# A change to a kernel

A Trainium2 kernel in Tile. Each change is traced through the code before it is run; then its result is given, and at the end why.

## The inputs

From the reference program:

~~~python
D_MODEL = 1024
BATCH = 1
SEQ = 256
DEPTH = 2
HEAD_DIM = 64
BLOCK = 128
A_GROUPS = ((128, 1), (512, 4), (2048, 16))
A_HEADS = 12
A_W = A_HEADS * HEAD_DIM
B_Q_HEADS = 16
B_KV_HEADS = 2
B_WINDOW = 128
B_QW = B_Q_HEADS * HEAD_DIM
B_KVW = B_KV_HEADS * HEAD_DIM
C_HEADS = 8
C_KEY_DIM = 64
C_VAL_DIM = 128
C_CHUNK = 128
C_QK = C_HEADS * C_KEY_DIM
C_V = C_HEADS * C_VAL_DIM
N_BRANCH = 3
D_FF = 2816
ROPE_THETA = 10000.0
LN_EPS = 1e-5
ALPHA = (2.0 * DEPTH) ** 0.25
BETA = (8.0 * DEPTH) ** -0.25
IN_SPLITS = (A_W, A_W, A_W, A_W, A_W, A_W, A_W, A_W, A_W, B_QW, B_KVW, B_KVW, C_QK, C_QK, C_V, C_V, N_BRANCH * D_MODEL)
V_COLS = (2, 5, 8, 11, 14)
IN_COLS = sum(IN_SPLITS)
kernel_name = 'hybrid_dilated_swa_retention_macaron_deepnorm'
_drawn_inputs = setup_inputs
def setup_inputs(seed: int = 0) -> dict:
    key = jax.random.key(seed)
    ks = jax.random.split(key, 20)
    f32 = jnp.float32
    def nrm(k, shape, scale):
        return jax.random.normal(k, shape, f32) * scale
    x = jax.random.normal(ks[0], (BATCH, SEQ, D_MODEL), f32)
    offsets = jax.random.randint(ks[1], (BATCH, 1), 0, 4096, dtype=jnp.int32)
    positions = (jnp.arange(SEQ, dtype=jnp.int32)[None, :] + offsets).astype(jnp.int32)
    col_scale = jnp.concatenate([jnp.full((n,), BETA if i in V_COLS else 1.0, f32) for i, n in enumerate(IN_SPLITS)])
    w_in = nrm(ks[2], (DEPTH, D_MODEL, IN_COLS), D_MODEL ** -0.5) * col_scale
    gate_bias = nrm(ks[3], (DEPTH, N_BRANCH * D_MODEL), 0.02)
    attn_sinks = nrm(ks[4], (DEPTH, B_Q_HEADS), 0.5)
    w_proj_a = nrm(ks[5], (DEPTH, A_W, D_MODEL), BETA * A_W ** -0.5)
    w_proj_b = nrm(ks[6], (DEPTH, B_QW, D_MODEL), BETA * B_QW ** -0.5)
    w_proj_c = nrm(ks[7], (DEPTH, C_V, D_MODEL), BETA * C_V ** -0.5)
    w_out = nrm(ks[8], (DEPTH, D_MODEL, D_MODEL), BETA * D_MODEL ** -0.5)
    ffn1_up = nrm(ks[9], (DEPTH, D_MODEL, 2 * D_FF), D_MODEL ** -0.5)
    ffn1_down = nrm(ks[10], (DEPTH, D_FF, D_MODEL), BETA * D_FF ** -0.5)
    ffn2_up = nrm(ks[11], (DEPTH, D_MODEL, 2 * D_FF), D_MODEL ** -0.5)
    ffn2_down = nrm(ks[12], (DEPTH, D_FF, D_MODEL), BETA * D_FF ** -0.5)
    ln1_g = 1.0 + nrm(ks[13], (DEPTH, D_MODEL), 0.02)
    ln1_b = nrm(ks[14], (DEPTH, D_MODEL), 0.02)
    ln2_g = 1.0 + nrm(ks[15], (DEPTH, D_MODEL), 0.02)
    ln2_b = nrm(ks[16], (DEPTH, D_MODEL), 0.02)
    ln3_g = 1.0 + nrm(ks[17], (DEPTH, D_MODEL), 0.02)
    ln3_b = nrm(ks[18], (DEPTH, D_MODEL), 0.02)
    return {'x': x, 'positions': positions, 'w_in': w_in, 'gate_bias': gate_bias, 'attn_sinks': attn_sinks,
            'w_proj_a': w_proj_a, 'w_proj_b': w_proj_b, 'w_proj_c': w_proj_c, 'w_out': w_out,
            'ffn1_up': ffn1_up, 'ffn1_down': ffn1_down, 'ffn2_up': ffn2_up, 'ffn2_down': ffn2_down,
            'ln1_g': ln1_g, 'ln1_b': ln1_b, 'ln2_g': ln2_g, 'ln2_b': ln2_b, 'ln3_g': ln3_g, 'ln3_b': ln3_b}
def setup_inputs(seed=0):
    import zlib
    import numpy as np
    out = dict(_drawn_inputs(seed))
    spreads = {}
    factors = {'gate_bias': 64.0, 'attn_sinks': 25.19, 'w_proj_a': 4.295, 'w_proj_b': 4.003}
    for name, (base, spread) in spreads.items():
        noise = np.random.default_rng([zlib.crc32(name.encode()), seed]).standard_normal(out[name].shape)
        drawn = base * np.exp(spread * noise) if base else spread * noise
        out[name] = __import__('jax').numpy.asarray(drawn.astype(out[name].dtype))
    for name, factor in factors.items():
        out[name] = (out[name] * factor).astype(out[name].dtype)
    return out
~~~

## The kernel

This version passes the check below. Parts that the changes do not touch are left out, as marked.

~~~python
import math
from collections import deque
from contextlib import ExitStack
import numpy as np
import concourse.bass as bass
import concourse.tile as tile
from concourse import mybir
F32 = mybir.dt.float32
F32R = mybir.dt.float32r
BF16 = mybir.dt.bfloat16
I32 = mybir.dt.int32
AF = mybir.ActivationFunctionType
OP = mybir.AluOpType
PS = bass.MemoryType.PSUM
S, D, DEPTH, DFF = 256, 1024, 2, 2816
# ... lines 16 to 20 left out
OFF_QB = 9 * AW
OFF_KB = OFF_QB + 1024
OFF_CQ = OFF_KB + 256
OFF_CK = OFF_CQ + 512
# ... lines 25 to 32 stand in the diff
    return np.concatenate([np.arange(256 * j, 256 * j + 256), DFF + np.arange(256 * j, 256 * j + 256)])
def a_cols(part, s):
    return part * AW + 256 * s + np.arange(256)
def roped(cols):
    return cols.reshape(-1, 64)[:, HEAD_ORDER].reshape(-1)
def mixer_chunks():
    out = []
    for n in range(2):
        out.append(("cv", n, OFF_CV + 512 * n + np.arange(512)))
    out.append(("cq", 0, roped(OFF_CQ + np.arange(512))))
    out.append(("ck", 0, roped(OFF_CK + np.arange(512))))
# ... lines 44 to 58 stand in the diff
    return ([(0, r)] if r else []) + [(k, 4) for k in range(r, kt, 4)]
def plan():
    out = []
    std = lambda n: 512 * n + np.arange(512)
    def ffn(w):
        for j in range(11):
            out.append((w + "_up", "up", j, up_cols(j), 8))
        for n in range(2):
            out.append((w + "_down", "down", n, std(n), 22))
    ffn("ffn1")
    for kind, arg, cols in mixer_chunks():
        out.append(("w_in", kind, arg, cols, 8))
    gate = lambda b, n: out.append(("w_in", "gate", (b, n), OFF_G + 1024 * b + std(n), 8))
# ... lines 72 to 74 left out
    for n in range(2):
        gate(1, n)
    for b, w, kt in ((2, "w_proj_c", 8), (0, "w_proj_a", 6)):
        for n in range(2):
            gate(b, n)
            proj(b, n, w, kt)
    for n in range(2):
        out.append(("w_out", "out", n, std(n), 8))
    ffn("ffn2")
    return out
def unit_order():
    p = plan()
    units = [(c, k, n) for c, (_, _, _, _, kt) in enumerate(p) for k, n in k_groups(kt)]
# ... lines 88 to 97 stand in the diff
    h = np.arange(HC, dtype=f)
    lg = np.log1p(-np.exp2(f(-5.0) - h))
    i = np.arange(256, dtype=f)
    rel = i[None, :] - np.arange(128, dtype=f)[:, None]
    t = np.exp(lg[:, None, None] * np.maximum(rel, f(0.0)))
    t = np.where(rel >= 0, t, f(0.0)) * f(0.125)
    return np.ascontiguousarray(t.transpose(1, 0, 2)).astype(f)
class Kernel:
    PREP = 3
    STAGE = 3
    SLABS = 8
    def __init__(self, ctx, tc, a):
# ... lines 110 to 112 left out
        self.per = pool("per", bufs=1)
        self.wst = pool("wst", bufs=self.STAGE)
        self.whl = pool("whl", bufs=4)
        self.sml = pool("sml", bufs=4)
        self.acc = pool("acc", bufs=4, space=PS)
        self.pt = pool("pt", bufs=1, space=PS)
# ... lines 119 to 130 stand in the diff
        for g in gens:
            try:
                next(g)
                alive.append(g)
            except StopIteration:
                pass
        return alive
    def tick(self, half):
# ... lines 139 to 150 stand in the diff
    def busy(self):
        return self.waiting or self.fresh or self.pairs or self.tasks[0] or self.tasks[1]
    def drain(self):
        while self.busy():
            self.tick(0)
            self.tick(1)
    def build_units(self):
        self.chunks, self.units = [], []
        off = 0
        for l in range(DEPTH):
            p, us = unit_order()
            base = len(self.chunks)
            for c, (w, kind, arg, cols, kt) in enumerate(p):
# ... lines 164 to 168 left out
        for c, k, n, _ in self.units:
# ... lines 170 to 174 left out
    def dma_until(self, u):
        while self.dma_next <= min(u, len(self.units) - 1):
            _, _, n, off = self.units[self.dma_next]
            t = self.wst.tile([128, 4, 512], F32, name="ws")
# ... lines 179 to 183 left out
    def dma_early(self, v, k):
        _, _, n, off = self.units[v]
        if k == 0:
            self.staged[v] = self.wst.tile([128, 4, 512], F32, name="ws")
# ... lines 188 to 207 left out
    def lo_until(self, u):
        self.hi_until(u)
        while self.lo_next <= min(u, len(self.units) - 1):
# ... lines 211 to 214 left out
            self.nc.vector.tensor_tensor(wl[:, :n], ws[:, :n], wh[:, :n].bitcast(F32), op=OP.subtract)
            self.lo_next += 1
            self.dma_until(v + self.STAGE)
    def mm_unit(self, u, t, mid=None, tick=False):
        nc = self.nc
        c, k0, n, _ = self.units[u]
        ch = self.chunks[c]
        if ch["ps"][t] is None:
            ch["ps"][t] = self.acc.tile([128, 512], F32, name="acc")
# ... lines 224 to 235 stand in the diff
        for i, (c0, c1, f) in enumerate(parts):
            for k in range(n):
                if mid and k == n // 2:
                    mid()
                pairs = f(k0 + k, wh[:, k], wl[:, k])
                for j, (a, b) in enumerate(pairs):
                    first = k0 + k == 0 and i == 0 and j == 0
                    last = ch["left"][t] == 0 and k == n - 1 and j == 2
                    nc.tensor.matmul(ps[:, c0:c1], a, b, start=first, stop=last, skip_group_check=len(parts) > 1)
# ... lines 245 to 249 left out
    def parts(self, ch, t):
        kind = ch["kind"]
        def pairs(k):
            if kind == "down":
                return self.hT[0][:, k], self.hT[1][:, k]
            if kind in ("proj", "out"):
                hi, lo = (self.mT if kind == "out" else self.yT[ch["arg"][0]])[k // 4]
                return hi[:, k % 4], lo[:, k % 4]
            return self.xT[0][:, k], self.xT[1][:, k]
        def tokens(i, order, c0=0, c1=512):
            def f(k, wh, wl):
                h, l = (order(v, i) for v in pairs(k))
                return (l, wh[:, c0:c1]), (h, wl[:, c0:c1]), (h, wh[:, c0:c1])
            return f
        def channels(b):
            def f(k, wh, wl):
                h, l = pairs(k)
                c = slice(128 * b, 128 * b + 128)
# ... lines 268 to 281 stand in the diff
        self.ident = self.per.tile([128, 128], F32, name="ident")
        load = lambda t, n: nc.sync.dma_start(self.x[t][:, 512 * n:512 * n + 512],
                                              a["x"][128 * t:128 * t + 128, 512 * n:512 * n + 512])
        nc.scalar.dma_start(self.ident, a["ident"])
# ... lines 286 to 291 left out
        load(1, 1)
        for v in (1, 2):
            for k in range(4):
# ... lines 295 to 301 stand in the diff
        self.cos = self.per.tile([128, 256], F32, name="cos")
        self.sin = self.per.tile([128, 256], F32, name="sin")
        self.gbias = self.per.tile([128, DEPTH, 3, 8], F32, name="gbias")
        self.st = [self.per.tile([128, 2, 6], F32, name=f"st{t}") for t in range(2)]
    def warm_up(self, n):
        if n == 6:
            self.zero = self.fp.tile([128, 512], BF16, name="zero")
            self.nc.vector.memset(self.zero, 0.0)
            self.warm = self.p1.tile([128, 512], F32, name="S", bufs=2)
        for _ in range(n):
            self.nc.tensor.matmul(self.warm, self.zero[:, :128], self.zero, start=True, stop=True)
    def late_setup(self):
        nc, a, p = self.nc, self.a, self.fp
        sk, ps = a["attn_sinks"], a["pos"]
        pos = p.tile([128, 256], I32, name="pos")
        freq = p.tile([128, 2], F32, name="freq")
        for _ in range(4):
# ... lines 319 to 323 left out
        q.dma_start(self.sink, bass.AP(tensor=sk.tensor, offset=sk.offset, ap=[[0, 128], [HB, DEPTH], [1, HB]]))
        q.dma_start(self.mask, a["mask"])
        for _ in range(6):
# ... lines 327 to 345 left out
        nc.scalar.activation(self.sin, ang, AF.Sin, scale=freq[:, 1:2])
# ... lines 347 to 359 left out
        self.nc.vector.tensor_tensor(lo, ps, hi.bitcast(F32), op=OP.subtract)
    def x_transposes(self, t, js=(0, 1)):
        nc = self.nc
        for j in js:
# ... lines 364 to 368 left out
            sl = lambda v: v[:, 4 * j:4 * j + 4, 128 * t:128 * t + 128]
# ... lines 370 to 373 left out
        nc.vector.scalar_tensor_tensor(xs, xs, scale, ps, op0=OP.mult, op1=OP.add)
        nc.vector.bn_stats(self.st[t][:, n], xs)
    def norm(self, t, eps):
# ... lines 377 to 382 left out
        for n in range(2):
            sl = slice(512 * n, 512 * n + 512)
# ... lines 385 to 407 left out
        ps = self.pt.tile([128, 2, 256], F32, name="T")
# ... lines 409 to 418 left out
    def rope(self, dst, ps):
        nc = self.nc
        n = ps.shape[1]
        t1, t2 = (self.mp.tile([128, 2, 256], F32, name="rt", bufs=3)[:, :n] for _ in range(2))
        trig = lambda v: v[:, None, :].to_broadcast([128, n, 256])
        nc.vector.stream_shuffle(t2, ps, SWAP)
        nc.vector.tensor_tensor(t1, ps, trig(self.cos), op=OP.mult)
        nc.vector.tensor_tensor(t2, t2, trig(self.sin), op=OP.mult)
        dst(t1, t2)
    def roped(self, half, ps, slab, order="nat"):
        dst = slab[:, 2 * half:2 * half + 2]
        ps = ps.rearrange("p (b t) -> p b t", b=2)
        def add(t1, t2):
            if order == "nat":
# ... lines 433 to 491 stand in the diff
    def vb_task(self, vT):
        nc = self.nc
        ps = self.pt.tile([128, 2, 128], F32, name="T")
        for t in range(2):
# ... lines 496 to 691 stand in the diff
        self.roped(t, ps, self.cqk[0])
    def done_ck(self, ch, t, ps):
        if t == 0:
            self.cqk[1] = self.new_slab()
        self.roped(t, ps, self.cqk[1])
        if t == 1:
            for p in range(HC // 2):
                self.queue(self.c_pair(p), "two")
            self.dec = []
            for i in range(2):
                d = self.new_slab()
                self.nc.gpsimd.dma_start(d, self.a["decay"][:, 4 * i:4 * i + 4])
                self.dec.append(d)
    def done_cg(self, ch, t, ps):
        nc, n = self.nc, ch["arg"]
        assert self.c_done >= 4 * n + 4
        z = self.mp.tile([128, 512], F32, name="rt", bufs=3)
        nc.scalar.activation(z, ps, AF.Silu)
        y = self.y[2][:, t, 512 * n:512 * n + 512]
# ... lines 711 to 724 stand in the diff
        Sp = self.two_S()
        Q, K = ([x[64 * e:64 * e + 64, p] for e in range(2)] for x in self.cqk)
        for e in range(2):
# ... lines 728 to 749 stand in the diff
        nc.scalar.activation(r, U, AF.Copy)
        yield
        for i in range(4):
            nc.vector.bn_stats(st[:, i], r[:, i // 2, i % 2])
            nc.vector.bn_aggr(mv[:, i], st[:, i:i + 1])
        rs = self.sml.tile([128, 4], F32, name="crs", bufs=2)
        nc.vector.tensor_scalar(rs, mv[:, :, 1], EPS, None, op0=OP.add)
        nc.gpsimd.tensor_tensor(rs, rs, self.nhalf, op=OP.pow)
        yield
        for i in range(4):
            nc.vector.tensor_scalar(r[:, i // 2, i % 2], r[:, i // 2, i % 2], mv[:, i, 0:1], rs[:, i:i + 1],
                                    op0=OP.subtract, op1=OP.mult)
        self.c_done = 2 * p + 2
        yield
    def pair(self):
        return tuple(self.mp.tile([128, 4, 256], F32R, name="slab", bufs=self.SLABS) for _ in range(2))
    def queue_yT(self, br, nb):
        self.yT[br] = {}
        for half in range(2):
            self.tasks[half].append(self.yT_task(br, range(2 * half, nb, 4)))
    def yT_task(self, br, blocks):
        nc = self.nc
# ... lines 772 to 785 stand in the diff
    def done_gate(self, ch, t, ps):
        nc, (br, n) = self.nc, ch["arg"]
        g = self.mp.tile([128, 512], F32, name="rt", bufs=3)
        self.gate[n, t] = g
        for i in range(2):
            sl = slice(256 * i, 256 * i + 256)
            b = 4 * n + 2 * t + i
            nc.scalar.activation(g[:, sl], ps[:, sl], AF.Sigmoid, bias=self.gbias[:, ch["layer"], br, b:b + 1])
        if br == 1:
            m = self.m[:, 2 * n + t]
            nc.vector.tensor_tensor(m, m, g, op=OP.mult)
# ... lines 797 to 803 stand in the diff
            return
        g = self.gate[n, t]
        nc.vector.tensor_tensor(g, ps, g, op=OP.mult)
        nc.vector.tensor_tensor(m, m, g, op=OP.add)
        if br == 0:
            if t == 0:
                self.mT.append(self.pair())
            hi, lo = self.mT[n]
            self.split(hi[:, 2 * t:2 * t + 2], lo[:, 2 * t:2 * t + 2], m.rearrange("p (b t) -> p b t", b=2))
            if n == 1 and t == 1:
                self.load_gain(self.nc.gpsimd, 2, ch["layer"], [self.mp.tile([128, 1024], F32, name="slab", bufs=self.SLABS)
                                                for _ in range(2)])
    def done_out(self, ch, t, ps):
        n = ch["arg"]
# ... lines 818 to 820 left out
    def open_phase(self, kind, l):
        es = ExitStack()
        if kind == "ffn":
            self.fp = es.enter_context(self.tc.tile_pool(name="ffn", bufs=1, reuse_waits="tile"))
            self.hT = [self.fp.tile([128, 22, 256], F32R, name=f"hT{i}") for i in range(2)]
# ... lines 826 to 833 stand in the diff
        self.build_units()
        self.setup()
        W = 3
        which = {"ffn1": 1, "mix": 2, "ffn2": 3}
        phases = []
        for u, (c, _, _, _) in enumerate(self.units):
            ph = (self.chunks[c]["layer"], self.phase_name(c))
            if not phases or phases[-1][0] != ph:
                phases.append([ph, u, u])
            phases[-1][2] = u + 1
        for i, ((l, name), s, e) in enumerate(phases):
            es = self.open_phase("mix" if name == "mix" else "ffn", l)
            if i == 0:
                first = s + 1
# ... lines 848 to 858 left out
            else:
                first = s + W
# ... lines 861 to 875 left out
            self.drain()
# ... lines 877 to 888 left out
        for t in range(2):
            for n in range(2):
                sl = slice(512 * n, 512 * n + 512)
# ... lines 892 to 900 left out
def host_arrays(inputs):
# ... lines 902 to 904 left out
    for l in range(DEPTH):
        p, us = unit_order()
        mats = {g: get({"ffn1_up": "ffn1_up", "ffn1_down": "ffn1_down"}.get(g, g))[l] for g in {c[0] for c in p}}
        for c, k, n in us:
            g, _, _, cols, _ = p[c]
# ... lines 910 to 942 left out
~~~

## The check

Each version is built for the chip and then run in the instruction-level simulator with its race detector on. The run must end, and the outputs must be finite and agree with the reference within bounds. A version can fail by a data race, a semaphore race, a deadlock, NaN or inf, wrong values, a read of memory that it has not written, or a refusal by the build. The simulator fills memory that was never written with NaN and refuses most reads of bytes that still belong to an earlier tile. Tile gives a tile its slot at its first write; tiles of one tag take their slots in the order in which the code first writes them, while other ready work may be reordered; a deadlock over slots is found when the kernel is built. The race detector takes semaphore waits and drains, with what follows from them, as order. Queue order serves between TensorE's matmuls and transposes, except in the row-tile case below; on another engine it does not order a compute instruction's write after an earlier compute instruction's read, whatever the distance. It also counts as data races, when nothing orders them, two engines on one PSUM bank and 32-partition quadrant, reads included; two matmuls from different row tiles of one tiling mode into one bank and quadrant; and two Pool instructions in which different Q7 cores both read or both write the same 16 partitions, the cores being counted from each operand's start partition. A wait on an engine's compute instruction covers its earlier compute instructions. Most reads of SBUF or PSUM bytes last written under another tensor's name are refused, padding included.

## Change 1, to the kernel above

~~~diff
--- before.py
+++ after.py
@@ -25,8 +25,7 @@
 OFF_CV = OFF_CK + 512
 OFF_CG = OFF_CV + 1024
 OFF_G = OFF_CG + 1024
-PI_ORDER = np.concatenate([np.arange(0, S, 2), np.arange(1, S, 2)])
-NEAR_ORDER = np.concatenate([128 * t + np.arange(c, 128, 2) for t in range(2) for c in range(2)])
+NEAR_ORDER = np.concatenate([np.arange(r, 128, 4) for r in range(4)])
 HEAD_ORDER = np.array([16 * (n // 32) + n % 16 + 32 * (n % 32 // 16) for n in range(64)])
 SWAP = [i ^ 16 for i in range(32)]
 def up_cols(j):
@@ -44,15 +43,15 @@
     for n in range(2):
         out.append(("bq", n, roped(OFF_QB + 512 * n + np.arange(512))))
     aqk = lambda s, g: out.append(("aqk", (s, g), np.concatenate([roped(a_cols(3 * g, s)), roped(a_cols(3 * g + 1, s))])))
-    out.append(("bkv", 0, np.concatenate([roped(OFF_KB + np.arange(128)), OFF_KB + 128 + np.arange(128), a_cols(8, 0)])))
+    out.append(("bkv", 0, np.concatenate([roped(OFF_KB + np.arange(128)), OFF_KB + 128 + np.arange(128), a_cols(2, 0)])))
     for n in range(2):
         out.append(("cg", n, OFF_CG + 512 * n + np.arange(512)))
     for s in range(3):
         for g in range(3):
             aqk(s, g)
-        out.append(("av12", s, np.concatenate([a_cols(2, s), a_cols(5, s)])))
         if s == 1:
-            out.append(("av3", 1, np.concatenate([a_cols(8, 1), a_cols(8, 2)])))
+            out.append(("av0", 0, np.concatenate([a_cols(2, 1), a_cols(2, 2)])))
+        out.append(("avf", s, np.concatenate([a_cols(5, s), a_cols(8, s)])))
     return out
 def k_groups(kt):
     r = kt % 4
@@ -88,10 +87,10 @@
     return p, units
 def masks():
     i = np.arange(256)
-    near = 128 + NEAR_ORDER[:128, None] - i
-    far = PI_ORDER[:128, None] - PI_ORDER[:128]
+    near = 128 + NEAR_ORDER[:, None] - i
+    far = np.arange(128)[:, None] % 64 - i[:64]
     d = i[128:, None] - i
-    ok = [(near >= 0) & (near <= 128), (far >= 0) & (far % 4 == 0), (far >= 0) & (far % 16 == 0), (d >= 0) & (d <= 127)]
+    ok = [(near >= 0) & (near <= 128), far >= 0, (far >= 0) & (far % 4 == 0), (d >= 0) & (d <= 127)]
     return np.ascontiguousarray(np.where(np.concatenate(ok, axis=1), 0.0, NEG).astype(np.float32))
 def decay():
     f = np.float32
@@ -119,12 +118,11 @@
         self.p1 = pool("p1", bufs=1, space=PS)
         self.tasks, self.fresh = [[], []], []
         self.pairs = []
-        self.one = -2
         self.waiting = deque()
         self.now = 0
     def start(self, gen):
         self.fresh.append(gen)
-    def queue(self, gen, kind="one"):
+    def queue(self, gen, kind):
         self.waiting.append((self.now + 2, gen, kind))
     def step(self, gens):
         alive = []
@@ -139,12 +137,10 @@
         self.pairs = self.step(self.pairs)
         alive = self.step(self.tasks[half])
         kind = self.waiting and self.waiting[0][0] <= self.now and self.waiting[0][2]
-        if kind == "one" or kind and half == 1 and self.now >= self.one + 2:
+        if kind == "quad" and not self.pairs or kind and kind != "quad" and half == 1:
             g = self.waiting.popleft()[1]
             next(g)
-            (self.pairs if kind == "pair" else alive).append(g)
-            if kind == "one":
-                self.one = self.now
+            (alive if kind == "two" else self.pairs).append(g)
         self.tasks[half] = alive + self.fresh
         self.fresh = []
         self.now += 1
@@ -224,12 +220,13 @@
         ps = ch["ps"][t]
         wh, wl = self.ready[u]
         if k0 == 0 and t == 0:
-            if ch["kind"] == "av12" and ch["arg"] == 2:
+            if ch["kind"] == "avf" and ch["arg"] == 2:
+                assert self.b_done == 4
                 self.queue_yT(1, 8)
             elif ch["kind"] == "gate" and ch["arg"] == (2, 0):
-                self.drain()
                 self.queue_yT(2, 8)
             elif ch["kind"] == "gate" and ch["arg"] == (0, 0):
+                self.drain()
                 self.queue_yT(0, 6)
         ch["left"][t] -= 1
         parts = self.parts(ch, t)
@@ -268,14 +265,11 @@
                 return (wl[:, c], h), (wh[:, c], l), (wh[:, c], h)
             return f
         nat = lambda v, i: v[:, 128 * i:128 * i + 128]
-        par = lambda v, i: v.rearrange("p (a c) -> p c a", c=2)[:, i]
         if kind in ("cq", "ck", "bq", "aqk", "gate", "proj") or kind == "up" and ch["arg"] > 1 or kind == "bkv" and t == 0:
             return [(256 * b, 256 * b + 256, channels(2 * t + b)) for b in range(2)]
-        if kind == "av12":
-            return [(0, 256, tokens(t, nat, 0, 256)), (256, 512, tokens(t, par, 256, 512))]
         if kind == "bkv":
-            return [(256 * i, 256 * i + 256, tokens(i, par, 256)) for i in range(2)]
-        return [(0, 512, tokens(t, par if kind == "av3" else nat))]
+            return [(256 * i, 256 * i + 256, tokens(i, nat, 256)) for i in range(2)]
+        return [(0, 512, tokens(t, nat))]
     def setup(self):
         nc, a = self.nc, self.a
         self.x = [self.per.tile([128, 1024], F32, name=f"x{t}") for t in range(2)]
@@ -295,7 +289,7 @@
                 self.dma_early(v, k)
         self.dma_until(self.STAGE - 1)
         self.xT = [self.per.tile([128, 8, 256], F32R, name=f"xT{i}") for i in range(2)]
-        self.mask = self.per.tile([128, 768], F32, name="mask")
+        self.mask = self.per.tile([128, 640], F32, name="mask")
         self.sink = self.per.tile([128, DEPTH, HB], F32, name="sink")
         self.nhalf = self.per.tile([128, 4], F32, name="nhalf")
         nc.vector.memset(self.nhalf, -0.5)
@@ -433,59 +427,54 @@
                 self.nc.vector.tensor_tensor(dst, t1, t2, op=OP.add)
                 return
             for b in range(2):
-                if order == "par":
-                    v = lambda x: x[:, b].rearrange("p (a c) -> p c a", c=2)
-                    d = dst[:, b].rearrange("p (c a) -> p c a", c=2)
+                if order == "quad":
+                    v = lambda x: x[:, b].rearrange("p (a c) -> p c a", c=4)
+                    d = dst[:, b].rearrange("p (c a) -> p c a", c=4)
                 else:
-                    v = lambda x: x[:, b].rearrange("p (t a c) -> p t c a", t=2, c=2)
-                    d = dst[:, b].rearrange("p (t c a) -> p t c a", t=2, c=2)
+                    v = lambda x: x[:, b].rearrange("p (t a c) -> p t c a", t=2, c=4)
+                    d = dst[:, b].rearrange("p (t c a) -> p t c a", t=2, c=4)
                 self.nc.vector.tensor_tensor(d, v(t1), v(t2), op=OP.add)
         self.rope(add, ps)
-    def split_heads(self, r, hi, lo):
-        nc = self.nc
-        own = (slice(0, 64), slice(64, 128))
-        to = lambda e, i: (own[e] if i == 0 else own[1 - e],) if hi is lo else own
-        head = lambda v, p, e: v.rearrange("p (b e) t -> p e b t", e=2)[p, e]
-        for e in range(2):
-            for p in to(e, 0):
-                nc.scalar.activation(head(hi, p, e), r[own[e]], AF.Copy)
-        yield
-        for e in range(2):
-            for p in to(e, 1):
-                nc.vector.tensor_tensor(head(lo, p, e), r[own[e]], head(hi, own[e], e).bitcast(F32), op=OP.subtract)
-        yield
     def new_slab(self):
         return self.mp.tile([128, 4, 256], F32, name="slab", bufs=self.SLABS)
-    def new_y(self):
-        return self.mp.tile([128, 2, 1024], F32, name="y", bufs=3)
+    def new_y(self, form="p (t c) -> p t c", n=2):
+        d = dict(zip("bt" if n == 8 else "tc", (n, 2048 // n)))
+        return self.mp.tile([128, 2048], F32, name="y", bufs=3).rearrange(form, **d)
     def done_aqk(self, ch, t, ps):
         s, g = ch["arg"]
         if t == 0:
             self.aqk[s, g] = self.new_slab()
-        self.roped(t, ps, self.aqk[s, g], "par" if g else "nat" if t else "near")
-    def va(self, s):
-        if s not in self.av:
-            self.av[s] = self.mp.tile([128, 3, 2, 256], F32, name="va", bufs=2)
-        return self.av[s]
-    def done_av12(self, ch, t, ps):
-        s = ch["arg"]
-        self.nc.scalar.activation(self.va(s)[:, 0:2, t], ps.rearrange("p (g c) -> p g c", g=2), AF.Copy)
-        if t == 1 and s != 1:
-            self.queue_a(s)
-    def done_av3(self, ch, t, ps):
-        for s in (1, 2):
-            self.nc.scalar.activation(self.va(s)[:, 2, t], ps[:, 256 * s - 256:256 * s], AF.Copy)
+        self.roped(t, ps, self.aqk[s, g], "quad" if g else "nat" if t else "near")
+    def done_av0(self, ch, t, ps):
+        if t == 0:
+            self.vn = self.mp.tile([128, 2, 2, 256], F32, name="vn")
+        self.nc.scalar.activation(self.vn[:, :, t], ps.rearrange("p (s c) -> p s c", s=2), AF.Copy)
+    def done_avf(self, ch, t, ps):
+        nc, s = self.nc, ch["arg"]
+        if t == 0:
+            self.vf[s] = self.mp.tile([128, 4, 256], F32, name="va", bufs=2)
+            self.stage = self.new_slab().rearrange("p (t g) c -> p t g c", t=2)
+        nc.scalar.activation(self.stage[:, t], ps.rearrange("p (g c) -> p g c", g=2), AF.Copy)
+        for r in range(4):
+            for g in range(2):
+                p0 = 64 * g + 32 * t
+                nc.gpsimd.dma_start(self.vf[s][p0:p0 + 32, r], self.stage[r::4, t, g])
         if t == 1:
-            self.queue_a(1)
+            self.queue(self.a_quad(s), "quad")
     def done_bkv(self, ch, t, ps):
         nc = self.nc
         if t == 1:
-            self.y[0] = self.new_y()
-            nc.scalar.activation(self.y[0][:, :, 768:], ps.rearrange("p (t c) -> p t c", t=2), AF.Copy)
+            self.y[0] = self.new_y("p (b t) -> p b t", 8)
+            nc.scalar.activation(self.y[0][:, 6:8], ps.rearrange("p (t c) -> p t c", t=2), AF.Copy)
             return
-        self.kb = tuple(self.mp.tile([128, 2, 256], F32R, name=f"kb{i}") for i in range(2))
-        self.vb = self.mp.tile([128, 2, 128], F32, name="vb", bufs=1)
-        self.rope_split(ps[:, None, :256], *self.kb)
+        self.kb = self.mp.tile([128, 2, 256], F32, name="kb")
+        self.vb = self.mp.tile([128, 2, 128], F32, name="vb")
+        def add(t1, t2):
+            for n in range(2):
+                r = slice(64 * n, 64 * n + 64)
+                for e in range(2):
+                    nc.vector.tensor_tensor(self.kb[64 * e:64 * e + 64, n], t1[r, 0], t2[r, 0], op=OP.add)
+        self.rope(add, ps[:, None, :256])
         vT = self.mp.tile([128, 512], F32, name="rt", bufs=3)
         nc.scalar.activation(vT[:, :256], ps[:, 256:], AF.Copy)
         self.start(self.vb_task(vT))
@@ -496,196 +485,193 @@
             nc.tensor.transpose(ps[:, t], vT[:, 128 * t:128 * t + 128], self.ident)
         nc.scalar.activation(self.vb, ps, AF.Copy)
         yield
-    def queue_a(self, s):
-        for item in (self.near_pair, self.far_pair):
-            for b in range(2):
-                self.queue(item(s, b), "pair")
-    def at(self):
-        return self.mp.tile([128, 512], F32, name="at", bufs=4)
-    def transpose_p(self, P, n):
-        nc = self.nc
-        ps = self.pt.tile([128, 512], F32, name="T")
-        for i in range(n):
-            nc.tensor.transpose(ps[:, 128 * i:128 * i + 128], P[:, 128 * i:128 * i + 128], self.ident)
-        nc.scalar.activation(P[:, :128 * n], ps[:, :128 * n], AF.Copy)
-    def softmax(self, P, Sp, cols, masks, nm, den):
-        nc = self.nc
-        mx = self.sml.tile([128, 2], F32, name="mx")
-        for t in range(2):
-            nc.vector.tensor_tensor_reduce(out=P[:, cols[t]], in0=Sp[:, cols[t]], in1=masks[t], op0=OP.add, op1=OP.max,
-                                           scale=1.0, scalar=-3e38, accum_out=mx[:, t:t + 1])
-        nc.vector.tensor_scalar(nm, mx, -0.125, None, op0=OP.mult)
-        for t in range(2):
-            nc.scalar.activation(P[:, cols[t]], P[:, cols[t]], AF.Exp, bias=nm[:, t:t + 1], scale=0.125, accum_out=den[:, t:t + 1])
+    def probs(self, spare=False):
+        p = self.far_probs() if spare else self.mp.tile([128, 768], F32, name="an", bufs=2)
+        return p[:, :768].rearrange("p (e k) -> p e k", e=2)
+    def far_probs(self):
+        return self.mp.tile([128, 1024], F32, name="af")
     def two_S(self):
         return [self.p1.tile([128, 512], F32, name="S", bufs=2) for _ in range(2)]
-    def near_pair(self, s, b):
-        nc = self.nc
-        if b == 0:
-            self.a_near[s] = self.sml.tile([128, 2, 2, 4], F32, name="near", bufs=2)
-            self.a_stat[s] = self.sml.tile([128, 2, 2, 2, 4], F32, name="stat", bufs=2)
-        near, stat = self.a_near[s], self.a_stat[s]
-        own = (slice(0, 64), slice(64, 128))
-        k = self.aqk[s, 0]
+    def transpose_p(self, P, lo, hi, spare=False):
+        nc = self.nc
+        ps = self.p1.tile([128, 512], F32, name="S", bufs=2) if spare else self.pt.tile([128, 512], F32, name="T")
+        for i in range(lo, hi):
+            nc.tensor.transpose(ps[:, 128 * (i - lo):128 * (i - lo) + 128], P[:, 128 * i:128 * i + 128], self.ident)
+        nc.scalar.activation(P[:, 128 * lo:128 * hi], ps[:, :128 * (hi - lo)], AF.Copy)
+    def pair_scores(self, q, k):
         Sp = self.two_S()
         for t in range(2):
-            for e, r in enumerate(own):
-                nc.tensor.matmul(Sp[e][:, 128 * t:128 + 256 * t], k[r, b, 128 * t:128 * t + 128],
-                                 k[r, 2 + b, :128 * t + 128], start=True, stop=True)
-        P = []
+            for e in range(2):
+                r = slice(64 * e, 64 * e + 64)
+                self.nc.tensor.matmul(Sp[e][:, 128 * t:128 + 256 * t], q[r, 128 * t:128 * t + 128],
+                                      k[r, :128 * t + 128], start=True, stop=True)
+        return Sp
+    def masked(self, P, Sp, mask, mx):
+        self.nc.vector.tensor_tensor_reduce(out=P, in0=Sp, in1=mask, op0=OP.add, op1=OP.max, scale=1.0, scalar=-3e38,
+                                            accum_out=mx)
+    def exp(self, P, nm, den):
+        self.nc.scalar.activation(P, P, AF.Exp, bias=nm, scale=0.125, accum_out=den)
+    TILES = (slice(0, 128), slice(128, 384))
+    def near_scores(self, s, b, stat):
+        nc = self.nc
+        k = self.aqk[s, 0]
+        Sp = self.pair_scores(k[:, b], k[:, 2 + b])
+        P = self.probs()
+        mx = self.sml.tile([128, 2, 2], F32, name="mx")
         for e in range(2):
-            P.append(self.at())
-            h = 2 * b + e
-            self.softmax(P[e], Sp[e], (slice(0, 128), slice(128, 384)), (self.mask[:, 128:256], self.mask[:, 0:256]),
-                         near[:, 0, :, h], near[:, 1, :, h])
-        yield
-        yield
-        self.transpose_p(P[0], 3)
-        yield
-        self.transpose_p(P[1], 3)
-        if b == 1:
             for t in range(2):
-                for c in range(2):
-                    nc.vector.tensor_copy(stat[own[t], :, 0, c], near[own[c], :, t])
-        yield
-        if b == 0:
-            self.a_u[s] = self.p1.tile([128, 2, 4, 64], F32, name="U")
-        U = self.a_u[s]
-        for e in range(2):
-            h = 2 * b + e
-            v = self.av[s][:, 0, :, 64 * h:64 * h + 64]
-            nc.tensor.matmul(U[:, 0, h], P[e][:, 0:128], v[:, 0], start=True, stop=True)
-            nc.tensor.matmul(U[:, 1, h], P[e][:, 128:256], v[:, 0], start=True, stop=False)
-            nc.tensor.matmul(U[:, 1, h], P[e][:, 256:384], v[:, 1], start=False, stop=True)
-            if h == 3:
-                for t in range(2):
-                    for c in range(2):
-                        nc.scalar.activation(self.y[0][own[t], c, 256 * s:256 * s + 256].rearrange("p (h d) -> p h d", d=64),
-                                             U[own[c], t], AF.Copy)
-        yield
-    def far_pair(self, s, b):
-        nc = self.nc
-        stat = self.a_stat[s]
-        own = (slice(0, 64), slice(64, 128))
-        Sp = self.two_S()
-        for t in range(2):
-            tq = slice(128 * t, 128 * t + 128)
-            for g in (1, 2):
-                k = self.aqk[s, g]
-                for e, r in enumerate(own):
-                    nc.tensor.matmul(Sp[e][:, 256 * t + 128 * g - 128:256 * t + 128 * g], k[r, b, tq], k[r, 2 + b, tq],
-                                     start=True, stop=True)
-        P = []
-        for e in range(2):
-            P.append(self.at())
-            h = 2 * b + e
-            self.softmax(P[e], Sp[e], (slice(0, 256), slice(256, 512)), (self.mask[:, 256:512],) * 2,
-                         stat[:, 0, 1, :, h], stat[:, 1, 1, :, h])
-        yield
-        yield
-        self.transpose_p(P[0], 4)
-        yield
-        self.transpose_p(P[1], 4)
-        if b == 1:
-            top = self.sml.tile([128, 2, 4], F32, name="top", bufs=2)
-            f = self.a_f = self.sml.tile([128, 2, 2, 4], F32, name="f", bufs=2)
-            w = self.sml.tile([128, 2, 2, 4], F32, name="w", bufs=2)
-            nc.vector.tensor_tensor(top, stat[:, 0, 0], stat[:, 0, 1], op=OP.min)
-            for g in range(2):
-                nc.vector.tensor_tensor(f[:, g], top, stat[:, 0, g], op=OP.subtract)
-            nc.scalar.activation(f, f, AF.Exp)
-            nc.vector.tensor_tensor(w, f, stat[:, 1], op=OP.mult)
-            nc.vector.tensor_tensor(top, w[:, 0], w[:, 1], op=OP.add)
-            nc.vector.reciprocal(top, top)
-            for g in range(2):
-                nc.vector.tensor_tensor(f[:, g], f[:, g], top, op=OP.mult)
-        yield
-        if b == 0:
-            self.a_u[s] = self.p1.tile([128, 2, 4, 64], F32, name="U")
-        U = self.a_u[s]
+                self.masked(P[:, e, self.TILES[t]], Sp[e][:, self.TILES[t]], self.mask[:, 128 - 128 * t:256], mx[:, t, e:e + 1])
+        nc.vector.tensor_scalar(stat[:, 0, :, 2 * b:2 * b + 2], mx, -0.125, None, op0=OP.mult)
         for e in range(2):
             h = 2 * b + e
             for t in range(2):
-                for g in (1, 2):
-                    if s == 0 and g == 2:
-                        v = self.y[0][:, t, 768 + 64 * h:832 + 64 * h]
-                    else:
-                        v = self.av[s][:, g, t, 64 * h:64 * h + 64]
-                    i = 2 * t + g - 1
-                    nc.tensor.matmul(U[:, t, h], P[e][:, 128 * i:128 * i + 128], v, start=g == 1, stop=g == 2)
-            if h == 3:
-                z = self.mp.tile([128, 512], F32, name="rt", bufs=3)
+                self.exp(P[:, e, self.TILES[t]], stat[:, 0, t, h:h + 1], stat[:, 1, t, h:h + 1])
+        return P
+    def far_scores(self, s, stat):
+        nc = self.nc
+        Sp = self.two_S()
+        for b in range(2):
+            for rp in range(2):
+                for g in range(2):
+                    k = self.aqk[s, g + 1]
+                    c0 = 256 * b + 128 * rp + 64 * g
+                    for e in range(2):
+                        for c in range(2):
+                            r = slice(64 * e, 64 * e + 64)
+                            tq = slice(64 * (2 * rp + c), 64 * (2 * rp + c) + 64)
+                            nc.tensor.matmul(Sp[e][64 * c:64 * c + 64, c0:c0 + 64], k[r, b, tq], k[r, 2 + b, tq],
+                                             start=True, stop=True)
+        P = self.far_probs()
+        mx = self.sml.tile([128, 2, 4], F32, name="fx")
+        for b in range(2):
+            for e in range(2):
+                h = 2 * b + e
+                for rp in range(2):
+                    c0 = 256 * b + 128 * rp
+                    self.masked(P[:, 256 * h + 128 * rp:256 * h + 128 * rp + 128], Sp[e][:, c0:c0 + 128],
+                                self.mask[:, 256:384], mx[:, rp, h:h + 1])
+        nc.vector.tensor_scalar(stat[:, 0], mx, -0.125, None, op0=OP.mult)
+        for h in range(4):
+            for rp in range(2):
+                self.exp(P[:, 256 * h + 128 * rp:256 * h + 128 * rp + 128], stat[:, 0, rp, h:h + 1], stat[:, 1, rp, h:h + 1])
+        return P
+    def a_quad(self, s):
+        nc = self.nc
+        new = lambda n: self.sml.tile([128, 2, 2, 4], F32, name=n, bufs=2)
+        near, far, moved, f, w = (new(n) for n in ("near", "far", "moved", "af", "aw"))
+        places = [(slice(32 * r, 32 * r + 32), t, slice(64 * (r % 2) + 32 * t, 64 * (r % 2) + 32 * t + 32), r // 2)
+                  for r in range(4) for t in range(2)]
+        P = []
+        for b in range(2):
+            P.append(self.near_scores(s, b, near))
+            yield
+            yield
+        F = self.far_scores(s, far)
+        yield
+        for rows, t, to, rp in places:
+            nc.vector.tensor_copy(moved[to, :, rp], near[rows, :, t])
+        top = self.sml.tile([128, 2, 4], F32, name="top", bufs=2)
+        nc.vector.tensor_tensor(top, moved[:, 0], far[:, 0], op=OP.min)
+        for g, x in enumerate((moved, far)):
+            nc.vector.tensor_tensor(f[:, g], top, x[:, 0], op=OP.subtract)
+        nc.scalar.activation(f, f, AF.Exp)
+        for g, x in enumerate((moved, far)):
+            nc.vector.tensor_tensor(w[:, g], f[:, g], x[:, 1], op=OP.mult)
+        nc.vector.tensor_tensor(top, w[:, 0], w[:, 1], op=OP.add)
+        nc.vector.reciprocal(top, top)
+        for g in range(2):
+            nc.vector.tensor_tensor(f[:, g], f[:, g], top, op=OP.mult)
+        fn = self.sml.tile([128, 2, 4], F32, name="fn", bufs=2)
+        for rows, t, to, rp in places:
+            nc.vector.tensor_copy(fn[rows, t], f[to, 0, rp])
+        yield
+        for b in range(2):
+            for e in range(2):
                 for t in range(2):
-                    v = lambda x: x.rearrange("p (h d) -> p h d", d=64)
-                    y = v(self.y[0][:, t, 256 * s:256 * s + 256])
-                    bc = lambda g: self.a_f[:, g, t, :, None].to_broadcast([128, 4, 64])
-                    zt = v(z[:, 256 * t:256 * t + 256])
-                    nc.vector.tensor_tensor(zt, U[:, t], bc(1), op=OP.mult)
-                    nc.vector.tensor_tensor(y, y, bc(0), op=OP.mult)
-                    nc.vector.tensor_tensor(y, y, zt, op=OP.add)
-        yield
+                    sl = P[b][:, e, self.TILES[t]]
+                    nc.vector.tensor_scalar(sl, sl, fn[:, t, 2 * b + e:2 * b + e + 1], None, op0=OP.mult)
+        for h in range(4):
+            for rp in range(2):
+                sl = F[:, 256 * h + 128 * rp:256 * h + 128 * rp + 128]
+                nc.vector.tensor_scalar(sl, sl, f[:, 1, rp, h:h + 1], None, op0=OP.mult)
+        yield
+        for x, n in ((P[0], 6), (P[1], 6), (F, 8)):
+            x = x.rearrange("p e k -> p (e k)") if n == 6 else x
+            self.transpose_p(x, 0, 4)
+            self.transpose_p(x, 4, n, spare=True)
+            yield
+        yield
+        self.a_values(s, P, F)
+    def a_values(self, s, P, F):
+        nc = self.nc
+        U = self.p1.tile([128, 2, 256], F32, name="U")
+        near = self.y[0][:, 6:8] if s == 0 else self.vn[:, s - 1]
+        mm = lambda out, v, p, first, last: nc.tensor.matmul(out, v, p, start=first, stop=last, skip_group_check=True)
+        for b in range(2):
+            head = lambda e: (U[64 * e:64 * e + 64, b], slice(64 * (2 * b + e), 64 * (2 * b + e) + 64), P[b][:, e],
+                              F[:, 256 * (2 * b + e):256 * (2 * b + e) + 256])
+            for e in range(2):
+                u, v, p, _ = head(e)
+                mm(u.rearrange("p (r t a) -> p t r a", r=4, t=2), near[:, 0, v], p[:, 0:256], True, False)
+            for e in range(2):
+                u, v, p, _ = head(e)
+                mm(u.rearrange("p (r t a) -> p t r a", r=4, t=2)[:, 1], near[:, 1, v], p[:, 256:384], False, False)
+            for r in range(4):
+                for e in range(2):
+                    u, v, _, p = head(e)
+                    mm(u[:, 64 * r:64 * r + 64], self.vf[s][:, r, v], p[:, 64 * r:64 * r + 64], False, r == 3)
+        nc.scalar.activation(self.y[0][:, 2 * s:2 * s + 2].rearrange("p b (a r) -> p b r a", r=4),
+                             U.rearrange("p b (r a) -> p b r a", r=4), AF.Copy)
     def done_bq(self, ch, t, ps):
         n = ch["arg"]
         if t == 0:
-            self.bq[n] = self.pair()
+            self.bq[n] = self.new_slab()
             if n == 0:
-                self.y[1] = self.new_y()
-        q = self.bq[n][t]
-        self.rope_split(ps.rearrange("p (b t) -> p b t", b=2), q, q)
-    def rope_split(self, ps, hi, lo):
-        def add(t1, t2):
-            self.nc.vector.tensor_tensor(t1, t1, t2, op=OP.add)
-            gen = self.split_heads(t1, hi, lo)
-            next(gen)
-            self.start(gen)
-        self.rope(add, ps)
-    def b_item(self, n, h):
+                self.y[1] = self.new_y("p (b t) -> p b t", 8)
+        self.roped(t, ps, self.bq[n])
+    def b_pair(self, n, b):
         nc, l = self.nc, self.layer
-        q = h // 4
-        if h % 4 == 0:
-            self.b_den[n, q] = self.sml.tile([128, 2, 4], F32, name="bden", bufs=2)
-            self.b_es[n, q] = self.sml.tile([128, 2, 4], F32, name="bes", bufs=2)
-        den, es = self.b_den[n, q], self.b_es[n, q]
-        Q = self.bq[n][h // 4][:, h % 4]
-        Sp = self.p1.tile([128, 512], F32, name="S", bufs=2)
-        cols = (slice(0, 128), slice(128, 384))
-        for t in range(2):
-            for i in (1, 0):
-                nc.tensor.matmul(Sp[:, cols[t]], Q[:, 128 * t:128 * t + 128], self.kb[i][:, n, :128 * t + 128],
-                                 start=i == 1, stop=i == 0)
-        P = self.at()
-        mx = self.sml.tile([128, 2], F32, name="bmx")
-        mask = (self.mask[:, 640:768], self.mask[:, 512:768])
-        for t in range(2):
-            nc.vector.tensor_tensor_reduce(out=P[:, cols[t]], in0=Sp[:, cols[t]],
-                                           in1=mask[t], op0=OP.add, op1=OP.max, scale=1.0, scalar=-3e38, accum_out=mx[:, t:t + 1])
-        sk = self.sink[:, l, 8 * n + h:8 * n + h + 1]
-        nc.vector.tensor_scalar(mx, mx, 0.125, sk, op0=OP.mult, op1=OP.max)
-        nm = self.sml.tile([128, 2], F32, name="bnm")
+        Sp = self.pair_scores(self.bq[n][:, b], self.kb[:, n])
+        P = self.b_p[n, b] = self.probs((4 * n + b) % 3 == 2)
+        mx, nm, den, es = (self.sml.tile([128, 2, 2], F32, name=x) for x in ("bmx", "bnm", "bden", "bes"))
+        h = 8 * n + 2 * b
+        for e in range(2):
+            sk = self.sink[:, l, h + e:h + e + 1]
+            for t in range(2):
+                self.masked(P[:, e, self.TILES[t]], Sp[e][:, self.TILES[t]], self.mask[:, 512 - 128 * t:640], mx[:, e, t:t + 1])
+            nc.vector.tensor_scalar(mx[:, e], mx[:, e], 0.125, sk, op0=OP.mult, op1=OP.max)
         nc.vector.tensor_scalar(nm, mx, -1.0, None, op0=OP.mult)
-        for t in range(2):
-            nc.scalar.activation(P[:, cols[t]], P[:, cols[t]], AF.Exp, bias=nm[:, t:t + 1], scale=0.125,
-                                 accum_out=den[:, t, h % 4:h % 4 + 1])
-        nc.scalar.activation(es[:, :, h % 4], mx, AF.Exp, bias=sk, scale=-1.0)
-        yield
-        self.transpose_p(P, 3)
-        yield
-        if h % 4 == 0:
-            self.b_u[n, q] = self.p1.tile([128, 2, 4, 64], F32, name="U")
-        U = self.b_u[n, q]
+        for e in range(2):
+            sk = self.sink[:, l, h + e:h + e + 1]
+            for t in range(2):
+                self.exp(P[:, e, self.TILES[t]], nm[:, e, t:t + 1], den[:, e, t:t + 1])
+            nc.scalar.activation(es[:, e], mx[:, e], AF.Exp, bias=sk, scale=-1.0)
+        yield
+        nc.vector.tensor_tensor(den, den, es, op=OP.add)
+        nc.vector.reciprocal(den, den)
+        for e in range(2):
+            for t in range(2):
+                sl = P[:, e, self.TILES[t]]
+                nc.vector.tensor_scalar(sl, sl, den[:, e, t:t + 1], None, op0=OP.mult)
+        yield
+        x = P.rearrange("p e k -> p (e k)")
+        self.transpose_p(x, 0, 4)
+        yield
+        self.transpose_p(x, 4, 6)
+        if b % 2 == 0:
+            return
+        yield
+        U = self.p1.tile([128, 2, 256], F32, name="U")
         v = self.vb[:, :, 64 * n:64 * n + 64]
-        nc.tensor.matmul(U[:, 0, h % 4], P[:, 0:128], v[:, 0], start=True, stop=True)
-        nc.tensor.matmul(U[:, 1, h % 4], P[:, 128:256], v[:, 0], start=True, stop=False)
-        nc.tensor.matmul(U[:, 1, h % 4], P[:, 256:384], v[:, 1], start=False, stop=True)
-        if h % 4 == 3:
-            nc.vector.tensor_tensor(den, den, es, op=OP.add)
-            rd = self.sml.tile([128, 2, 4], F32, name="brd", bufs=2)
-            nc.vector.reciprocal(rd, den)
-            for t in range(2):
-                c0 = 512 * n + 256 * q
-                nc.vector.tensor_tensor(self.y[1][:, t, c0:c0 + 256].rearrange("p (h d) -> p h d", d=64),
-                                        U[:, t], rd[:, t, :, None].to_broadcast([128, 4, 64]), op=OP.mult)
-        yield
+        for i in range(2):
+            p = self.b_p[n, b - 1 + i]
+            for j in range(2):
+                for e in range(2):
+                    u = U[64 * e:64 * e + 64, i]
+                    nc.tensor.matmul(u[:, 128 * j:], v[:, j], p[:, e, 256 * j:256 + 128 * j], start=j == 0, stop=j == 1,
+                                     skip_group_check=True)
+        nc.scalar.activation(self.y[1][:, 4 * n + b - 1:4 * n + b + 1], U, AF.Copy)
+        self.b_done += 1
     def done_cq(self, ch, t, ps):
         if t == 0:
             self.cqk = [self.new_slab(), None]
@@ -711,14 +697,14 @@
         nc.vector.tensor_tensor(y, y, z, op=OP.mult)
         if n == 1 and t == 1:
             for i in range(2):
-                for h in range(8):
-                    self.queue(self.b_item(i, h))
+                for b in range(4):
+                    self.queue(self.b_pair(i, b), "pair")
     def done_cv(self, ch, t, ps):
         n = ch["arg"]
         if n == 0 and t == 0:
             self.y[2] = self.new_y()
         if t == 0:
-            self.cv[n] = self.mp.tile([128, 2, 512], F32, name="va", bufs=2)
+            self.cv[n] = self.mp.tile([128, 4, 256], F32, name="va", bufs=2).rearrange("p (t a) c -> p t (a c)", t=2)
         self.nc.scalar.activation(self.cv[n][:, t], ps, AF.Copy)
     def c_pair(self, p):
         nc = self.nc
@@ -728,22 +714,21 @@
             nc.tensor.matmul(Sp[e][:, 0:256], K[e][:, 0:128], Q[e], start=True, stop=True)
         for e in range(2):
             nc.tensor.matmul(Sp[e][:, 256:384], K[e][:, 128:256], Q[e][:, 128:256], start=True, stop=True)
-        A = []
+        A = self.probs(p == 2)
         for e in range(2):
             h = 2 * p + e
-            A.append(self.at())
             dec = self.dec[h // 4][:, h % 4]
-            nc.vector.tensor_tensor(A[e][:, 0:256], Sp[e][:, 0:256], dec, op=OP.mult)
-            nc.vector.tensor_tensor(A[e][:, 256:384], Sp[e][:, 256:384], dec[:, 0:128], op=OP.mult)
+            nc.vector.tensor_tensor(A[:, e, 0:256], Sp[e][:, 0:256], dec, op=OP.mult)
+            nc.vector.tensor_tensor(A[:, e, 256:384], Sp[e][:, 256:384], dec[:, 0:128], op=OP.mult)
         yield
         yield
         U = self.p1.tile([128, 2, 2, 128], F32, name="U")
         for e in range(2):
             h = 2 * p + e
             v = self.cv[h // 4][:, :, 128 * (h % 4):128 * (h % 4) + 128]
-            nc.tensor.matmul(U[:, 0, e], A[e][:, 0:128], v[:, 0], start=True, stop=True)
-            nc.tensor.matmul(U[:, 1, e], A[e][:, 128:256], v[:, 0], start=True, stop=False)
-            nc.tensor.matmul(U[:, 1, e], A[e][:, 256:384], v[:, 1], start=False, stop=True)
+            nc.tensor.matmul(U[:, 0, e], A[:, e, 0:128], v[:, 0], start=True, stop=True)
+            nc.tensor.matmul(U[:, 1, e], A[:, e, 128:256], v[:, 0], start=True, stop=False)
+            nc.tensor.matmul(U[:, 1, e], A[:, e, 256:384], v[:, 1], start=False, stop=True)
         st = self.sml.tile([128, 4, 6], F32, name="cst", bufs=2)
         mv = self.sml.tile([128, 4, 2], F32, name="cmv", bufs=2)
         r = self.y[2].rearrange("p t (h d) -> p t h d", d=128)[:, :, 2 * p:2 * p + 2]
@@ -772,14 +757,14 @@
         for b in blocks:
             if b // 4 not in self.yT[br]:
                 self.yT[br][b // 4] = self.pair()
-            ps = self.pt.tile([128, 2, 256], F32, name="T")
-            for i in range(2):
-                for t in range(2):
-                    if br == 0:
-                        dst = ps[:, i].rearrange("p (a c) -> p c a", c=2)[:, t]
-                    else:
-                        dst = ps[:, i, 128 * t:128 * t + 128]
-                    nc.tensor.transpose(dst, self.y[br][:, t, 128 * (b + i):128 * (b + i) + 128], self.ident)
+            if br == 2:
+                ps = self.pt.tile([128, 2, 256], F32, name="T")
+                for i in range(2):
+                    for t in range(2):
+                        nc.tensor.transpose(ps[:, i, 128 * t:128 * t + 128],
+                                            self.y[br][:, t, 128 * (b + i):128 * (b + i) + 128], self.ident)
+            else:
+                ps = self.y[br][:, b:b + 2]
             hi, lo = self.yT[br][b // 4]
             self.split(hi[:, b % 4:b % 4 + 2], lo[:, b % 4:b % 4 + 2], ps)
             yield
@@ -797,7 +782,7 @@
     def done_proj(self, ch, t, ps):
         nc, (br, n) = self.nc, ch["arg"]
         if br == 1 and n == 0 and t == 0:
-            self.m = self.mp.tile([128, 4, 512], F32, name="y", bufs=3)
+            self.m = self.mp.tile([128, 2048], F32, name="y", bufs=3).rearrange("p (n c) -> p n c", n=4)
         m = self.m[:, 2 * n + t]
         if br == 1:
             nc.scalar.activation(m, ps, AF.Copy)
@@ -826,8 +811,9 @@
         else:
             self.mp = es.enter_context(self.tc.tile_pool(name="mix", bufs=1, reuse_waits="tile"))
             self.layer = l
-            self.aqk, self.av, self.a_near, self.a_stat, self.a_u, self.y, self.bq = {}, {}, {}, {}, {}, {}, {}
-            self.b_den, self.b_es, self.b_u, self.cv, self.yT, self.gate = {}, {}, {}, {}, {}, {}
+            self.aqk, self.vf, self.y, self.bq = {}, {}, {}, {}
+            self.b_p, self.cv, self.yT, self.gate = {}, {}, {}, {}
+            self.b_done = 0
             self.mT = []
         return es
     def run(self):
~~~

### Trace

1. The diff in order.
 - `NEAR_ORDER` becomes 4 residues of 32 rows.
 - `mixer_chunks` gets `bkv` with `a_cols(2, 0)`, `av0`, and `avf`.
 - `masks` goes from 768 to 640 columns.
 - `queue`/`tick` gain the kind "quad" and lose `self.one`.
 - `mm_unit` moves the drain from gate (2,0) to gate (0,0).
 - `parts` is all `nat`.
 - `roped` splits by 4.
 - `y` is flat [128,2048]; branches 0 and 1 hold it channel-major.
 - New tags include `an` (2), `af` (1) and `vn` (1) in the `mix` pool; `va` shrinks; `kb` is one F32 tile.
 - A becomes `a_quad`, B becomes `b_pair`, and `c_pair` uses `probs`.
 - `yT_task` skips the transposes except for branch 2.

2. Mask columns. Near takes 256, far 64+64 and B 256, which makes 640. Near t=0 reads 128:256, where 128+q-(128+k)=q-k; t=1 reads 0:256. Far reads 256:384. B reads 512:640 for t=0 and 384:640 for t=1. Far row 64c+a minus key is `arange(128) % 64 - i[:64]`; a token distance divisible by 16 within one residue class is an index distance divisible by 4. All agree.

3. Does the query order match the statistics? Near row 32r+a of tile t is token 128t+4a+r. In quad order that token is column 64r+32t+a, so far row 64(r%2)+32t+a with rp=r//2. `places` for r=3, t=1 gives rows 96:128, target 64+32=96:128 and rp 1. For r=0, t=0 it gives 0:32 to 0:32, rp 0. `moved[to, :, rp]` and `fn[rows, t]` invert each other, and all 128 rows × 2 × 4 are written. Each copy has one input and starts on a quadrant.

4. Far scores. `Sp[e][64*c:64*c+64, c0:c0+64]` contracts over partitions 64e..64e+63. Could two row tiles hit one bank? Each bank `Sp[e]` sees only row tile e. Columns 256b+128rp+64g fill 512. Every region is a single completed matmul, so a later `start` clearing the bits harms no sum; the Trainium skill's PSUM page says data is not cleared.

5. Far transposes. Block 2h+rp of F has rows (c,a) and columns (g,key); transposed, rows are 64g+key and columns 64c+a. `p[:, 64*r:64*r+64]` with r=2rp+c selects them. `vf` row 64g+32t+i, slot r, receives `self.stage[r::4, t, g]`, token 128t+4i+r, key 32t+i. The 16 DMAs per s write all 128×4×256 elements before `a_quad(s)` is queued. The partition step of 4 sits in dim 0, which is where the skill's DMA page takes partitions from.

6. Accumulation in `a_values`. U is 512 fp32, one bank. For b=0, e=0 writes quadrants 0-1 and e=1 quadrants 2-3, each with one `start` over all 256 columns. The second near matmul adds to [:,1], and four far matmuls add 64 columns each. The start of b=1 clears b=0's bits only after b=0's last matmul, so finished data remains. The strided output "p t r a" maps moving column 128t+32r+a to 64r+32t+a, which matches step 3. The final copy puts 64r+a at token 4a+r. By the skill's PSUM rule, strided outputs set bits on their own columns, and the first matmul covers all of them.

7. Near values. `y[0][:, 6:8]` is written by `done_bkv` t=1 and read for s=0; A's outputs go to blocks 0..5, so there is no overlap. For s=1,2 `vn[:, s-1]` comes from `av0`, placed before `avf` 1.

8. B. `kb[64e.., n]` copies both kv heads to both halves; t1 and t2 start on the same partition. U per i: j=0 starts 256 columns with p 0:256, and j=1 adds 128: with 256:384. i=0 closes before i=1 starts. Output block 4n+b holds heads 8n+2b+e. `P` covers all 768 columns, so transposes 4..6 read written bytes.

9. Can the probability slots deadlock? Pair k starts at tick 2k, after `self.step(self.pairs)`. Odd pairs run U four ticks later: pairs 0,1 end at 6; 2,3 at 10; 4,5 at 14; 6,7 at 18. `an` goes to k=0,1,3,4,6,7. k=3 at tick 6 takes k=0's slot just after its U is emitted; k=4 at 8 takes k=1's; k=6 at 12 takes k=3's (10); k=7 at 14 takes k=4's (14, stepped first). `af` goes to k=2 and k=5: tick 10, freed at 10 by the step before. C: p=0 starts at 0 and is read at 4; p=3 starts at 6. Each fits exactly.

10. `va` and `slab`. The caller of `tick` is left out; the count of 4 ticks per 8-k chunk fits the `c_done` asserts. From `done_cg` 1, B's U ends near 21, quad 0 runs 21..32, and `avf` 2 starts near 48, so `vf[2]` finds `vf[0]` released and `b_done == 4` holds. Quad 1 runs about 38..49, and its slabs are last read near 42. At `avf` 2 the live slabs are three `aqk`, four `yT[1]` and one stage: 8 of 8. yT[2] comes after proj 1. yT[0] with mT is again 8, and the drain before gate (0,0) finishes A.

11. `y` has three slots. `m` is first written after the t=0 matmuls of proj (1,0), which need all of `yT[1]`, by which time the splits of `y[1]` are emitted.

12. PSUM: acc 4, T 1, S 2, U 1 are 8 banks. Spare transposes take S after the far reads. A quad starts only when `not self.pairs`, so quads do not interleave.

13. Space. at 8192 → an+af 10240; kb 4096 → 2048; va 12288 → 8192; vn +4096; mask −512. The net change is about −512 plus small statistics tiles.

14. Removed names: `PI_ORDER`, `split_heads`, `rope_split` and `self.one` have no printed users left. The kernel's declaration of the mask's DRAM shape is left out. F32 replaces the split products in B's scores, which loses no accuracy.

15. No fault follows from the printed lines. The riskiest access is the slab and `an` reuse with no spare slot, closed by stepping `self.pairs` before a start and by the count of 8. The multi-dimensional strided matmul output is next, closed by equal counts and three free dims. The forecast is a pass.

Verdict before the run: it passes the check (chance of passing: 81 in 100).

### Result

The version passed the check.

## Why change 1 passed

A near version deadlocked:

~~~text
DeadlockException: Deadlock detected!
Tile af_4660 (needed by I-4662, InstCustomDveAnt from kernel.py::512) is waiting for a slot of tag 'af' (without tag= or offset=, a tile's tag is its name) of pool 'mix' (bufs=1); all of that tag's slots are held by af_4474.
Tile ws_4750 (needed by I-4751, InstDMACopy from kernel.py::177) is waiting for a slot of tag 'ws' (without tag= or offset=, a tile's tag is its name) of pool 'wst' (bufs=3); all of that tag's slots are held by ws_4437, ws_4527, ws_4600.
If the tiles on a line above must be live at the same time, raise bufs= for their tag or give some of them another tag.
  line 927, in kernel: with tile.TileContext(nc) as tc:
~~~

From that version to this one:

~~~diff
--- before.py
+++ after.py
@@ -486,8 +486,6 @@
         nc.scalar.activation(self.vb, ps, AF.Copy)
         yield
-    def probs(self):
-        i = self.n_probs % 3
-        self.n_probs += 1
-        p = self.far_probs() if i == 2 else self.mp.tile([128, 768], F32, name="an", bufs=2)
+    def probs(self, spare=False):
+        p = self.far_probs() if spare else self.mp.tile([128, 768], F32, name="an", bufs=2)
         return p[:, :768].rearrange("p (e k) -> p e k", e=2)
     def far_probs(self):
@@ -635,5 +633,5 @@
         nc, l = self.nc, self.layer
         Sp = self.pair_scores(self.bq[n][:, b], self.kb[:, n])
-        P = self.b_p[n, b] = self.probs()
+        P = self.b_p[n, b] = self.probs((4 * n + b) % 3 == 2)
         mx, nm, den, es = (self.sml.tile([128, 2, 2], F32, name=x) for x in ("bmx", "bnm", "bden", "bes"))
         h = 8 * n + 2 * b
@@ -717,5 +715,5 @@
         for e in range(2):
             nc.tensor.matmul(Sp[e][:, 256:384], K[e][:, 128:256], Q[e][:, 128:256], start=True, stop=True)
-        A = self.probs()
+        A = self.probs(p == 2)
         for e in range(2):
             h = 2 * p + e
@@ -816,5 +814,5 @@
             self.aqk, self.vf, self.y, self.bq = {}, {}, {}, {}
             self.b_p, self.cv, self.yT, self.gate = {}, {}, {}, {}
-            self.b_done = self.n_probs = 0
+            self.b_done = 0
             self.mT = []
         return es
~~~

The place most easily broken is the `af` slot inside one `a_quad`. Both near tiles and F stay live together: `near_scores(s, 0)`, `near_scores(s, 1)` and `far_scores` allocate them, and `a_values` reads all three last. With `an` at `bufs=2` and `af` at one slot, this fits only if both near tiles come from `an`. Here `P = self.probs()` leaves `spare=False`, so they do. `b_pair` and `c_pair` pass `spare` by their own index, which cannot shift the quads.

The near version chose by a running counter, `i = self.n_probs % 3`. C takes counts 0 to 3, B 4 to 11, quad 0 takes 12 and 13 (remainders 0, 1), and quad 1 takes 14 and 15 (2, 0). Quad 1's first near tile therefore takes `af`, and its F needs the same slot while that tile's reads lie later in the same generator.

The message names `af_4660` waiting on `af_4474`. That this is quad 1 is likely, by the count; the message names no quad. The waiting `ws` tile is probably a consequence: weight units behind the block cannot be consumed. The deciding rule is the message's: a tile waits while all of its tag's slots are held.

On a chip. No chip run of this version is shown, and a pass in the simulator leaves that open.

The trace in hindsight. The forecast was right. Step 9 came nearest: its B and C ticks recount correctly, and they show that this index pattern releases slots in time. It stops at B and C. The quad's own demand, two near tiles plus F, is never counted, although the near version broke exactly there. Step 12 only keeps quads from interleaving.

Step 9's "Each fits exactly" is false. Only k=3, k=5 and k=7 start on the tick of the release. k=4 starts at 8 on a slot freed at 6, k=6 at 12 on one freed at 10, and C's p=3 at 6 on one freed at 4.

Step 10 leans on the left-out caller of `tick`, and step 14 on the left-out mask declaration. The pass settles both for the simulator, along with the space and strided-output doubts.

To carry over. When a helper picks between pool tags, list for each caller the tiles it holds at once and the tag each one gets. A counter shared by several callers must be run through all of them, up to the later items.
